# A change to a kernel

A Trainium2 kernel in raw Bass. Each change is traced through the code before it is run; then its result is given, and at the end why.

## The inputs

From the reference program:

~~~python
D_MODEL = 1024
BATCH = 1
SEQ = 1024
DEPTH = 1
DEC_BATCH = 8
DEC_SEQ = 8
PAST_LEN = 2048
PAGE_SIZE = 128
MLA_HEADS = 8
MLA_NOPE = 64
ROPE_DIM = 32
MLA_V = 64
Q_RANK = 256
KV_RANK = 128
RW_HEADS = 8
RW_HEAD_DIM = 64
RW_DIM = RW_HEADS * RW_HEAD_DIM
D_WLORA = 64
D_ALORA = 64
D_GLORA = 128
RW_COLS = 3 * RW_DIM + D_WLORA + D_ALORA + D_GLORA
D_MIX = MLA_HEADS * MLA_V + RW_DIM
IN_COLS = Q_RANK + KV_RANK + ROPE_DIM + RW_COLS
D_FF = 2816
ROPE_BASE = 10000.0
Q_BLOCK = 128
SM_SCALE = (MLA_NOPE + ROPE_DIM) ** -0.5
ALPHA = (2 * DEPTH) ** 0.25
BETA = (8 * DEPTH) ** -0.25
NEG = -1e30
LN_EPS = 1e-5
RMS_EPS = 1e-6
GN_EPS = 64e-5
kernel_name = 'hybrid_mla_rwkv7_macaron_deepnorm_step'
~~~

The reference program's inputs, by name, type and shape:

~~~text
x_prompt: float32 [1, 1024, 1024]
x_sample: float32 [8, 8, 1024]
cache_ckv: float32 [1, 160, 128, 128]
cache_krope: float32 [1, 160, 128, 32]
state_wkv: float32 [1, 8, 8, 64, 64]
state_shift: float32 [1, 8, 1792]
page_table: int32 [8, 16]
ln1_g: float32 [1, 1024]
ln1_b: float32 [1, 1024]
ffa_w_gate: float32 [1, 1024, 2816]
ffa_w_up: float32 [1, 1024, 2816]
ffa_w_down: float32 [1, 2816, 1024]
w_in: float32 [1, 1024, 2208]
q_norm_g: float32 [1, 256]
w_uq: float32 [1, 256, 8, 96]
kv_norm_g: float32 [1, 128]
w_uk: float32 [1, 128, 8, 64]
w_uv: float32 [1, 128, 8, 64]
shift_mu: float32 [1, 1792]
w0: float32 [1, 512]
w_lora_up: float32 [1, 64, 512]
a0: float32 [1, 512]
a_lora_up: float32 [1, 64, 512]
g_lora_up: float32 [1, 128, 512]
k_k: float32 [1, 512]
k_a: float32 [1, 512]
r_k: float32 [1, 8, 64]
lnx_g: float32 [1, 512]
lnx_b: float32 [1, 512]
w_out: float32 [1, 1024, 1024]
ln2_g: float32 [1, 1024]
ln2_b: float32 [1, 1024]
ffb_w_gate: float32 [1, 1024, 2816]
ffb_w_up: float32 [1, 1024, 2816]
ffb_w_down: float32 [1, 2816, 1024]
ln3_g: float32 [1, 1024]
ln3_b: float32 [1, 1024]
~~~

## The kernel

This version passes the check below. Parts that the changes do not touch are left out, as marked.

~~~python
import numpy as np
import concourse.bass as bass
from concourse import mybir
from contextlib import ExitStack
F32 = mybir.dt.float32
F32R = mybir.dt.float32r
I32 = mybir.dt.int32
ACT = mybir.ActivationFunctionType
ALU = mybir.AluOpType
AX = mybir.AxisListType
ds = bass.ds
D = 1024
P = 128
KD = D // P
# ... lines 15 to 19 left out
NT = NTP + 1
# ... lines 21 to 32 left out
def rows_of(t):
    return P if t < NTP else TS
# ... lines 35 to 40 left out
    def at(self, value):
        return value + self.base
# ... lines 43 to 47 left out
    def at(self, value):
        return self.sem.at(self.n + value)
class Chain:
    def __init__(self, sem):
        self.h, self.base, self.n, self.off = sem.h, sem.base, 0, 0
    def next(self):
        self.n += 1
        return self.off + self.n + self.base
# ... lines 56 to 63 left out
class LnSems:
    def __init__(self, nc, ctx):
# ... lines 66 to 68 left out
        self.scaled, self.gained, self.norm_made, self.gb_in = (sem(n) for n in ("scaled", "gained", "norm_made", "gb_in"))
        self.res_in = [sem(f"res_in{u}") for u in range(2)]
        self.stored = [sem(f"stored{u}") for u in range(ZS)]
class RowNorm:
    def __init__(self, nc, S, N, tiles, x_src, dst, g_dram, b_dram, bufs, half_sum):
        self.nc, self.S, self.N, self.tiles, self.x_src, self.dst = nc, S, N, tiles, x_src, dst
        self.g_dram, self.b_dram, self.half_sum = g_dram, b_dram, half_sum
        self.xt, self.zt, self.stats, self.mv, self.std, self.gb, self.bb = bufs
    def z(self, n):
        return self.zt[n % ZS][:rows_of(self.tiles[n]), :]
    def load_gains(self, sp):
        N = self.N
        sp.dma_start(self.gb, self.g_dram.to_broadcast([P, D])).then_inc(N.gb_in.h, 16)
        sp.dma_start(self.bb, self.b_dram.to_broadcast([P, D])).then_inc(N.gb_in.h, 16)
    def load_rows(self, sp, n):
        t, N = self.tiles[n], self.N
        if n >= 2:
            sp.wait_ge(N.z_made.h, N.z_made.at(2 * (n - 1)))
        sp.dma_start(self.xt[:rows_of(t), n % 2, :], self.x_src(t)).then_inc(N.res_in[n % 2].h, 16)
# ... lines 88 to 93 stand in the diff
        eng.wait_ge(q.h, q.at(16 * (n // ZS + 1)))
    def root(self, act, n):
        r, s, N = rows_of(self.tiles[n]), n % 2, self.N
        act.wait_ge(N.var_made.h, N.var_made.at(n + 1))
        self.nc.scalar.activation(self.std[:r, s, 0:1], self.mv[:r, s, 1:2], ACT.Sqrt, bias=self.S.ln_eps[:r, :]).then_inc(N.std_made.h, 1)
    def scale(self, act, n):
        r, s, z, N = rows_of(self.tiles[n]), n % 2, self.z(n), self.N
        act.wait_ge(N.scale_made.h, N.scale_made.at(n + 1))
        self.nc.scalar.activation(z, z, ACT.Identity, bias=self.std[:r, s, 1:2], scale=self.std[:r, s, 0:1]).then_inc(N.scaled.h, 1)
    def half(self, dve, chain, n, c):
        r, s, N = rows_of(self.tiles[n]), n % 2, self.N
        z, x, cols = self.z(n), self.xt[:r, s, :], slice(c * 512, (c + 1) * 512)
        if c == 0:
# ... lines 107 to 109 left out
            if n >= 2:
                dve.wait_ge(N.scaled.h, N.scaled.at(n - 1))
# ... lines 112 to 114 left out
        dve.wait_ge(chain.h, chain.next())
    def variance(self, dve, n):
        r, s, N = rows_of(self.tiles[n]), n % 2, self.N
        self.nc.vector.bn_aggr(self.mv[:r, s, :], self.stats[:r, s].rearrange("p a b -> p (a b)")).then_inc(N.var_made.h, 1)
    def inverse(self, dve, chain, n):
        r, s, N, std = rows_of(self.tiles[n]), n % 2, self.N, self.std
        dve.wait_ge(N.std_made.h, N.std_made.at(n + 1))
        self.nc.vector.reciprocal(std[:r, s, 0:1], std[:r, s, 0:1]).then_inc(chain.h, 1)
        dve.wait_ge(chain.h, chain.next())
        dve.wait_ge(N.var_made.h, N.var_made.at(n + 1))
        self.nc.vector.scalar_tensor_tensor(std[:r, s, 1:2], self.mv[:r, s, 0:1], -1.0, std[:r, s, 0:1], ALU.mult, ALU.mult).then_inc(
            N.scale_made.h, 1)
    def gain(self, dve, n):
        r, N = rows_of(self.tiles[n]), self.N
        z = self.z(n)[:, 0:D // 2]
        if n == 0:
            dve.wait_ge(N.gb_in.h, N.gb_in.at(32))
        dve.wait_ge(N.scaled.h, N.scaled.at(n + 1))
        self.nc.vector.tensor_tensor(z, z, self.gb[:r, 0:D // 2], ALU.mult).then_inc(N.gained.h, 1)
    def right(self, pool, chain, n):
        r, z, N = rows_of(self.tiles[n]), self.z(n), self.N
        if n == 0:
            pool.wait_ge(N.gb_in.h, N.gb_in.at(32))
        pool.wait_ge(N.scaled.h, N.scaled.at(n + 1))
        self.nc.gpsimd.tensor_tensor(z[:, D // 2:], z[:, D // 2:], self.gb[:r, D // 2:], ALU.mult).then_inc(chain.h, 1)
# ... lines 140 to 145 stand in the diff
PIECES = (((0, 512),), ((0, 288), (288, 288)))
HALF, LEFT, RIGHT = 544, 256, 288
NE = NF // 2
UNITS = 2 * NE
UP = 7 * UNITS
DSLOTS = 7 * NE
WSLOTS = DSLOTS + NE
SLOTS = UP + WSLOTS
# ... lines 154 to 157 left out
X_ORDER = (4, 0, 5, 1, 6, 2, 7, 3, 8)
# ... lines 159 to 165 left out
class FfnSems:
    def __init__(self, nc, ctx):
# ... lines 168 to 174 left out
        self.xraw_made, self.xs_made, self.xlo_made, self.slo_made = (sem(n) for n in ("xraw_made", "xs_made", "xlo_made", "slo_made"))
        self.t_made, self.w_hi, self.w_split, self.slot_done, self.o_done = (sem(n) for n in ("t_made", "w_hi", "w_split", "slot_done",
# ... lines 177 to 182 left out
        self.tok_hi, self.tok_lo, self.tok_done = Later(self.xhi_made, 3 * 5), Later(self.xlo_made, 3 * 5), Later(self.x_turned, NT)
# ... lines 184 to 187 left out
        self.scale_made, self.scaled, self.left_made, self.right_made = (sem(n) for n in ("scale_made", "scaled", "left_made",
                                                                                          "right_made"))
    def close(self):
        for s, n in ((self.x_turned, NT + 3), (self.xhi_made, 3 * 5 + 2), (self.shi_made, 4 * 5 + 4 * NE), (self.xraw_made, 5 + 4),
                     (self.xs_made, 4 * 5 + 4 * NE), (self.xlo_made, 3 * 5 + 2), (self.slo_made, 4 * 5 + 12), (self.t_made, 4 * UNITS + NT),
                     (self.w_hi, SLOTS), (self.w_split, SLOTS), (self.slot_done, UP + DSLOTS - LAST), (self.o_done, 4),
# ... lines 194 to 196 left out
                     (self.z_made, len(TAKEN)), (self.var_made, NT), (self.std_made, NT), (self.scale_made, NT), (self.scaled, NT),
# ... lines 198 to 212 left out
class FfnEnd:
    def __init__(self, Q, by_tile, row_scale, row_sum, row_norm, rows_right, store_rows):
        self.Q = Q
# ... lines 216 to 219 left out
    def split(self, eng):
        eng.wait_ge(self.Q.w_split.h, self.Q.w_split.at(SLOTS))
# ... lines 222 to 234 left out
def ffn(nc, S, blk, tag, x_src, wg, wu, wd, g_dram, b_dram, dst, scratch, before, last_stage):
    Q = S.ffn
# ... lines 237 to 239 left out
    with ExitStack() as ctx:
# ... lines 241 to 243 left out
        TB = sb("T", [P, 4 * 512])
# ... lines 245 to 270 left out
        ps = ctx.enter_context(nc.psum_tensor(f"ps_{tag}", [P, 8, 512], F32))
        T = TB[:].rearrange("p (j c) -> p j c", j=4)
        gb, bb = TB[:, :D], TB[:, D:2 * D]
# ... lines 274 to 366 left out
        def by_tile(pe, a):
            if a == 0:
                pe.wait_ge(Q.w_split.h, Q.w_split.at(SLOTS))
# ... lines 370 to 377 left out
        def scale(act, p):
            r, z = rows_of(ROWS[p]), z_of(ROWS[p])[:, edge(p):]
            act.wait_ge(Q.scale_made.h, Q.scale_made.at(p + 1))
            nc.scalar.activation(z, z, ACT.Identity, bias=std[:r, p % XS, 1:2], scale=std[:r, p % XS, 0:1]).then_inc(Q.scaled.h, 1)
# ... lines 382 to 385 left out
        def take(dve, name, a):
# ... lines 387 to 409 left out
            V.tensor_tensor(out, src, bank, ALU.add).then_inc(Q.z_made.h, 1)
        def half_stats(dve, chain, p, dh):
# ... lines 412 to 420 left out
            V.bn_stats(stats[:rows_of(t), p % XS, dh, :], z_half(t, dh)).then_inc(chain.h, 1)
            dve.wait_ge(chain.h, chain.next())
# ... lines 423 to 425 left out
        def inverse(dve, chain, p):
            r, s = rows_of(ROWS[p]), p % XS
            dve.wait_ge(Q.std_made.h, Q.std_made.at(p + 1))
            V.reciprocal(std[:r, s, 0:1], std[:r, s, 0:1]).then_inc(chain.h, 1)
            dve.wait_ge(chain.h, chain.next())
            dve.wait_ge(Q.var_made.h, Q.var_made.at(p + 1))
            V.scalar_tensor_tensor(std[:r, s, 1:2], mv[:r, s, 0:1], -1.0, std[:r, s, 0:1], ALU.mult, ALU.mult).then_inc(
                Q.scale_made.h, 1)
        def centred(dve, p):
# ... lines 435 to 438 left out
            V.scalar_tensor_tensor(z, z, mv[:r, s, 0:1], gb[:r, :edge(p)], ALU.subtract, ALU.mult).then_inc(Q.centred.h, 1)
        def left(dve, p):
# ... lines 441 to 443 left out
            V.scalar_tensor_tensor(z, z, std[:r, s, 0:1], bb[:r, :edge(p)], ALU.mult, ALU.add).then_inc(Q.left_made.h, 1)
# ... lines 445 to 453 left out
        def right(pool, chain, p):
            r, z = rows_of(ROWS[p]), z_of(ROWS[p])[:, edge(p):]
            pool.wait_ge(Q.scaled.h, Q.scaled.at(p + 1))
            nc.gpsimd.tensor_tensor(z, z, gb[:r, edge(p):], ALU.mult).then_inc(chain.h, 1)
            pool.wait_ge(chain.h, chain.next())
            nc.gpsimd.tensor_tensor(z, z, bb[:r, edge(p):], ALU.add).then_inc(Q.right_made.h, 1)
# ... lines 460 to 463 left out
        def _(sp):
            def load_x(k):
# ... lines 466 to 470 left out
                sp.dma_start(xin(k % 4)[:rows_of(t)], x_src(t)).then_inc(Q.x_in[k % 4].h, 16)
            def load_w(l):
                if l >= WB:
                    m = l - WB
                    last = 7 * (m // 2) + 6 if m < 2 * UNITS else UP + 2 * (m - 2 * UNITS) + 2
                    sp.wait_ge(Q.w_split.h, Q.w_split.at(last))
                out, arrived = wraw[:, l % WB, :], Q.w_in[l % WB].h
                if l < 2 * UNITS:
                    u, g = divmod(l, 2)
                    src, out = up[u % 2][:, :, u // 2 + g * NE, :], out.rearrange("p (k c) -> p k c", c=P)
                    sp.dma_start(out, src).then_inc(arrived, 16)
                elif l < 2 * UNITS + NE:
                    sp.dma_start(out.rearrange("p (a c) -> p a c", a=2), down[:, :, l - 2 * UNITS, :]).then_inc(arrived, 16)
                else:
                    for a in range(2):
                        i, j = divmod(2 * (l - 2 * UNITS - NE) + a + NE, NE)
                        src = {1: t_dram[3, j], 2: down[:, 0, NE + j, :], 3: down[:, 1, NE + j, :], 4: t_dram[0, j], 5: t_dram[1, j],
                               6: t_dram[2, j]}[i]
                        if i in (1, 4, 5, 6):
                            sp.wait_ge(Q.d_out.h, Q.d_out.at(16 * NE))
                        sp.dma_start(out[:, a * 512:(a + 1) * 512], src).then_inc(arrived, 16)
# ... lines 492 to 563 left out
            for s in range(DSLOTS):
# ... lines 565 to 574 left out
                if s == 22:
                    sp.wait_ge(Q.w_split.h, Q.w_split.at(UP))
                    sp.dma_start(gb, g_dram.to_broadcast([P, D])).then_inc(Q.gb_in.h, 16)
                    sp.dma_start(bb, b_dram.to_broadcast([P, D])).then_inc(Q.gb_in.h, 16)
# ... lines 579 to 587 left out
        def _(pe):
            def turn(k):
# ... lines 590 to 592 left out
                if before is None and j in (2, 3):
                    pe.wait_ge(Q.xlo_made.h, Q.xlo_made.at(3 * (j - 2) + (1 if k % 2 == 0 else 3)))
                if before is not None and j in (1, 2):
                    pe.wait_ge(Q.xlo_made.h, Q.xlo_made.at(3 * (j - 1) + (1 if k % 2 == 0 else 3)))
                if q == 0:
                    pe.wait_ge(Q.xlo_made.h, Q.xlo_made.at(3 * 3))
# ... lines 599 to 606 left out
            def up_slot(u, i):
                n = 7 * u + i
                if u == 0 and i in (0, 2):
                    pe.wait_ge(Q.xlo_made.h, Q.xlo_made.at(12 + {0: 2, 2: 3}[i]))
                elif u == 0 and i != 6:
                    if i == 1:
                        pe.wait_ge(Q.xlo_made.h, Q.xlo_made.at(15))
# ... lines 614 to 631 left out
                pe.wait_ge(Q.w_split.h, Q.w_split.at(n + 1))
# ... lines 633 to 680 left out
            def down_slot(i, j):
                pe.wait_ge(Q.w_split.h, Q.w_split.at(weights_of(i, j) + (2 if i == 0 else 1)))
# ... lines 683 to 688 left out
                        down_bank_free(i, a)
                    last = down_part(pe, i, j, a)
                if tokens and j < NE - 1:
                    last = token_part(i, j)
                last.then_inc(Q.product_done.h, 1)
            pe.wait_ge(S.const_ready.h, S.const_ready.at(1))
            if before is not None:
# ... lines 696 to 703 stand in the diff
            for i in range(7):
                for j in range(NE if i < 6 else NE - LAST):
                    down_slot(i, j)
            if last_stage:
                for a in range(4):
                    by_tile(pe, a)
        @blk.scalar
        def _(act):
            def copy(out, src):
                return nc.scalar.activation(out, src, ACT.Copy)
            def x_parts(j, first=None, second=None):
                q = ITEMS[j]
                a11, a12, a21, a22 = quadrants(q)
                act.wait_ge(Q.x_turned.h, Q.x_turned.at(min(2 * j + 1, NT)))
                if before is None and j in (2, 3):
                    act.wait_ge(Q.slo_made.h, Q.slo_made.at(4 * (j - 1)))
                if before is not None and j in (1, 2):
                    act.wait_ge(Q.slo_made.h, Q.slo_made.at(4 * j))
                if before is not None:
                    before.item(act, j)
                copy(sums(q, 2), a21).then_inc(Q.xraw_made.h, 1)
                for i, src in ((6, a22), (0, a11), (2, a12)):
                    if i == 0:
                        act.wait_ge(Q.x_turned.h, Q.x_turned.at(min(2 * j + 2, NT)))
                    copy(item_of(q, i, 0), src).then_inc(Q.xhi_made.h, 1)
# ... lines 729 to 735 stand in the diff
            def fill(n):
                wait_source(act, n)
                if n >= WC:
                    wait_weight_slot(act, n - WC)
                if before is not None and n in (WC - 2, WC - 1):
                    act.wait_ge(Q.slo_made.h, Q.slo_made.at(4 * 4))
                copy(W[:, n % WC, 0, :], source(n)).then_inc(Q.w_hi.h, 1)
# ... lines 743 to 873 left out
        def _(dve):
            chain = Chain(S.dve_chain)
            def x_parts(j, first=None, second=None):
                q = ITEMS[j]
                a11, a12, _, a22 = quadrants(q)
                made = Q.xs_made
                def low_part(i, src):
                    V.tensor_tensor(item_of(q, i, 1), src, item_of(q, i, 0).bitcast(F32), ALU.subtract).then_inc(Q.xlo_made.h, 1)
                dve.wait_ge(Q.xraw_made.h, Q.xraw_made.at(j + 1))
                dve.wait_ge(Q.xhi_made.h, Q.xhi_made.at(3 * j + (1 if q else 3)))
                V.tensor_tensor(sums(q, 0), sums(q, 2), a22, ALU.add).then_inc(made.h, 1)
                low_part(6, a22)
                if first is not None:
                    first()
                dve.wait_ge(made.h, made.at(4 * j + 1))
# ... lines 889 to 897 stand in the diff
                low_part(2, a12)
            def weight_sum(u, j):
                if j == 0 and u == 0:
                    dve.wait_ge(Q.slo_made.h, Q.slo_made.at(12))
                elif j == 0:
                    dve.wait_ge(Q.w_split.h, Q.w_split.at(7 * u))
                for g in range(2):
                    l = 2 * u + g
# ... lines 906 to 912 left out
            def fill(n):
# ... lines 914 to 920 left out
                V.tensor_tensor(W[:, n % WC, 1, :], source(n), W[:, n % WC, 0, :].bitcast(F32), ALU.subtract).then_inc(Q.w_split.h, 1)
            def add_first(u, j):
                dve.wait_ge(Q.snap_made.h, Q.snap_made.at(3 * u + j + 1))
                V.tensor_tensor(snap[:, j, :], snap[:, j, :], snap[:, 0, :], ALU.add).then_inc(chain.h, 1)
                dve.wait_ge(chain.h, chain.next())
            def combine(u, j):
# ... lines 927 to 936 left out
                V.tensor_tensor(out, part, pair_bank(bank), ALU.add).then_inc(made.h, 1)
# ... lines 938 to 946 left out
            def hidden_sums(e, part):
# ... lines 948 to 950 left out
                if part == 0:
                    dve.wait_ge(Q.h_made.h, Q.h_made.at(4 * e + 4))
                    V.tensor_tensor(s1, q[1], q[3], ALU.add).then_inc(Q.hs_made.h, 1)
# ... lines 954 to 966 left out
            def token_sum(name, dh, bank):
# ... lines 968 to 973 left out
                V.tensor_tensor(z, z, low[:TS, dh, :], ALU.add).then_inc(chain.h, 1)
                dve.wait_ge(chain.h, chain.next())
                V.tensor_tensor(z, z, ps[:TS, bank, :], ALU.add).then_inc(Q.z_made.h, 1)
# ... lines 977 to 1059 left out
        def _(pool):
# ... lines 1061 to 1068 left out
            def add_sum(t, dh, a):
                z = z_half(t, dh)
                G_.tensor_tensor(z, z, usum[:, a, :], ALU.add).then_inc(Q.added.h, 1)
            def sums_low(n, parts):
                q = ITEMS[n]
                for m in parts:
                    j = (3, 1, 4, 5)[m]
                    pool.wait_ge(Q.shi_made.h, Q.shi_made.at(4 * n + m + 1))
                    G_.tensor_tensor(item_of(q, j, 1), sums(q, m), item_of(q, j, 0).bitcast(F32), ALU.subtract).then_inc(Q.slo_made.h, 1)
# ... lines 1078 to 1137 left out
def in_projection(nc, S, blk, before, x_src, w_in, A, rope_tab, prep, pend, bon, lat, shift_out, ckv_out, krope_out, sems, late, first):
# ... lines 1139 to 1141 left out
    with ExitStack() as ctx:
# ... lines 1143 to 1175 left out
        ps = ctx.enter_context(nc.psum_tensor("ps_pj", [P, 8, 512], F32))
        x_in, w_arrived = [sem(f"x_in{u}") for u in range(XN)], [sem(f"w_in{u}") for u in range(WR)]
        x_turned, xhi_made, xlo_made = sem("x_turned"), sem("xhi_made"), sem("xlo_made")
        w_hi, w_split, step_done, c_done = sem("w_hi"), sem("w_split"), sem("step_done"), sem("c_done")
# ... lines 1180 to 1235 left out
        def _(sp):
            def load_x(n):
# ... lines 1238 to 1240 left out
                sp.dma_start(xin[:rows_of(n), n % XN, :], x_src(n)).then_inc(x_in[n % XN].h, 16)
            def load_w(s):
                if s >= 2 * NSEQ:
                    return
                if s >= WR:
                    sp.wait_ge(w_split.h, w_split.at(s - WR + 1))
                c = SEQ[s % NSEQ]
                if isinstance(c, tuple):
                    src = wM[:, 2 * c[1]:2 * c[1] + 2, :]
                    dst = wraw[:, s % WR, :2 * MLA_COLS].rearrange("p (k c) -> p k c", k=2)
                else:
                    src, dst = wT[:, :, c, :], wraw[:, s % WR, :].rearrange("p (k c) -> p k c", c=P)
                sp.dma_start(dst, src).then_inc(w_arrived[s % WR].h, 16)
# ... lines 1254 to 1281 left out
        def _(pe):
            def turn(n):
                pe.wait_ge(x_in[n % XN].h, x_in[n % XN].at(16 * (n // XN + 1)))
                if n in (2, 3):
                    pe.wait_ge(xlo_made.h, xlo_made.at(n - 1))
                if n in (4, 5):
                    pe.wait_ge(t1_made.h, t1_made.at(RWS))
                if n >= 6:
                    pe.wait_ge(xlo_made.h, xlo_made.at(n - 1))
# ... lines 1291 to 1294 left out
            def m_step(b, j):
                s = b * NSEQ + j
                pe.wait_ge(w_split.h, w_split.at(s + 1))
# ... lines 1298 to 1310 left out
            def c_step(b, i):
                s, r = b * NSEQ + i, rw_step(b, i)
                pe.wait_ge(w_split.h, w_split.at(s + 1))
# ... lines 1314 to 1367 left out
            for b in range(2):
# ... lines 1369 to 1382 left out
                pe.wait_ge(xlo_made.h, xlo_made.at(4 + 5 * b))
# ... lines 1384 to 1565 left out
        def _(dve):
            chain = Chain(S.dve_chain)
            V = nc.vector
            def x_lo(n):
                dve.wait_ge(xhi_made.h, xhi_made.at(n + 1))
                c = x_cols(n)
                V.tensor_tensor(xlo[:, :, c], turn_view(n), xhi[:, :, c].bitcast(F32), ALU.subtract).then_inc(xlo_made.h, 1)
# ... lines 1573 to 1579 left out
            def squares(b):
                for n, t in enumerate(BLOCKS[b]):
                    r = rows_of(t)
                    dve.wait_ge(c32_made.h, c32_made.at(t + 1))
                    for h, (o, w) in enumerate(((0, QR), (QR, KVR))):
# ... lines 1585 to 1589 left out
                        else:
                            last.then_inc(chain.h, 1)
                            dve.wait_ge(chain.h, chain.next())
            def inverse_roots(b):
# ... lines 1594 to 1596 left out
                dve.wait_ge(chain.h, chain.next())
            def normed(t):
# ... lines 1599 to 1607 left out
                V.tensor_tensor(nrm[:r, s, QR + KVR:], rot[:r, s, 0, :], rot[:r, s, 1, :], ALU.add).then_inc(nrm_made.h, 1)
# ... lines 1609 to 1635 left out
            def decays(b, p):
# ... lines 1637 to 1640 left out
                V.tensor_tensor_scan(cs[:, :n], scan_mask[:, :n], sig[:, p, :n], 0.0, ALU.mult, ALU.add).then_inc(chain.h, 1)
                dve.wait_ge(chain.h, chain.next())
# ... lines 1643 to 1647 left out
                dve.wait_ge(chain.h, chain.next())
                V.tensor_tensor(dm[:, :n], dd[:, :n], sig[:, p, :n], ALU.subtract).then_inc(dm_made.h, 1)
            def keys(b, p):
# ... lines 1651 to 1656 left out
                dve.wait_ge(chain.h, chain.next())
# ... lines 1658 to 1681 left out
            def finish(b, p):
# ... lines 1683 to 1685 left out
                dve.wait_ge(chain.h, chain.next())
# ... lines 1687 to 1691 left out
                dve.wait_ge(chain.h, chain.next())
# ... lines 1693 to 1708 left out
            V.tensor_scalar(omu[:], mu[:], -1.0, 1.0, ALU.mult, ALU.add).then_inc(omu_made.h, 1)
            V.tensor_scalar(oka[:], vecs[:, 3, :], -1.0, 1.0, ALU.mult, ALU.add).then_inc(omu_made.h, 1)
# ... lines 1711 to 1872 left out
            return ctx.enter_context(nc.sbuf_tensor(f"{name}_pi", shape, F32, side="right"))
# ... lines 1874 to 1898 left out
def mla_prompt(nc, S, blk, lat, A, y_mla, inputs, sems, before, late, first):
    QD = HD + ROPE
    used = first.used
    with ExitStack() as ctx:
# ... lines 1903 to 1913 left out
        ps = ctx.enter_context(nc.psum_tensor("ps_mp", [P, 8, 512], F32))
# ... lines 1915 to 1921 left out
        def heads(eng, body, before=None):
# ... lines 1923 to 2073 left out
        def _(dve):
# ... lines 2075 to 2081 left out
            def maxima(h, i):
# ... lines 2083 to 2085 left out
                nc.vector.tensor_tensor(diag, diag, causal[:], ALU.add).then_inc(chain.h, 1)
# ... lines 2087 to 2184 left out
def mla_sample(nc, S, blk, lat, I, y_mla, sems, before, finished, used, group0):
    QD = HD + ROPE
    M = H * NQ
    with ExitStack() as ctx:
# ... lines 2189 to 2202 left out
        ps = ctx.enter_context(nc.psum_tensor("ps_ms", [P, 8, 512], F32))
# ... lines 2204 to 2400 left out
        def _(dve):
# ... lines 2402 to 2405 left out
            def maxima(p):
# ... lines 2407 to 2412 left out
                V.tensor_tensor(new, new, causal8[:], ALU.add).then_inc(chain.h, 1)
                dve.wait_ge(chain.h, chain.next())
# ... lines 2415 to 2417 left out
                dve.wait_ge(chain.h, chain.next())
                V.reduce_max(m[:, u, :], mx[:, u, :], AX.X).then_inc(chain.h, 1)
                dve.wait_ge(chain.h, chain.next())
# ... lines 2421 to 2429 left out
            dve.wait_ge(chain.h, chain.next())
            V.tensor_tensor(rot[:, :, hi], q[:, :, lo], table(1, hi), ALU.mult).then_inc(chain.h, 1)
            dve.wait_ge(chain.h, chain.next())
            V.tensor_tensor(q, q, table(0, slice(0, ROPE)), ALU.mult).then_inc(chain.h, 1)
            dve.wait_ge(chain.h, chain.next())
            V.tensor_tensor(q, q, rot[:], ALU.add).then_inc(q_roped.h, 1)
# ... lines 2436 to 2438 left out
            for p in range(NPR):
# ... lines 2440 to 2443 left out
                dve.wait_ge(chain.h, chain.next())
                V.reciprocal(rl[:, u, :], rl[:, u, :]).then_inc(chain.h, 1)
                dve.wait_ge(chain.h, chain.next())
# ... lines 2447 to 2488 left out
            return ctx.enter_context(nc.sbuf_tensor(f"{name}_fg", shape, F32, side="right"))
# ... lines 2490 to 2496 left out
def rwkv(nc, S, blk, prep, pend, bon, state_wkv, A, y_rw, states_out, sems, before, finished, group0):
    NP = NTP
    W = 2 * CH
    with ExitStack() as ctx:
# ... lines 2501 to 2514 left out
        IF, Q = sb("IF", [P, H, W]), sb("Q", [P, H, W])
# ... lines 2516 to 2520 left out
        ps = ctx.enter_context(nc.psum_tensor("ps_rk", [P, 8, 512], F32))
# ... lines 2522 to 2535 left out
        var_made, root_made, inv_made, scaled = sem("var_made"), sem("root_made"), sem("inv_made"), sem("scaled")
# ... lines 2537 to 2571 left out
        def scale(act, g):
# ... lines 2573 to 2576 left out
            last.then_inc(scaled.h, 1)
        def variances(dve, chain, g):
# ... lines 2579 to 2584 left out
            dve.wait_ge(chain.h, chain.next())
# ... lines 2586 to 2588 left out
        def inverses(dve, chain, g):
            dve.wait_ge(root_made.h, root_made.at(g + 1))
            nc.vector.reciprocal(hsd[:, 0, :], hsd[:, 0, :]).then_inc(chain.h, 1)
            dve.wait_ge(chain.h, chain.next())
# ... lines 2593 to 2616 left out
        def _(pe):
# ... lines 2618 to 2716 left out
            def inverse(g):
                pe.wait_ge(f_made.h, f_made.at(g + 1))
                for h in range(H):
                    for k in range(2):
                        last = diag(ps[:, 4, h * W:(h + 1) * W], GD[:, h, 1], IF[:, h], k)
                last.then_inc(q_done.h, 1)
# ... lines 2723 to 2915 left out
        def _(act):
# ... lines 2917 to 2961 left out
            def inverse(g):
                act.wait_ge(q_done.h, q_done.at(g + 1))
                if g >= 1:
                    act.wait_ge(p_done.h, p_done.at(g))
                copy(Q[:].rearrange("p h c -> p (h c)"), ps[:, 4, :], ACT.Copy).then_inc(q_made.h, 1)
# ... lines 2967 to 3016 left out
        def _(dve):
# ... lines 3018 to 3039 left out
            def x_parts(g):
                dve.wait_ge(x_done.h, x_done.at(g + 1))
                if g >= 2:
                    dve.wait_ge(h_done.h, h_done.at(g - 1))
                V.tensor_tensor(X[:, g % 2], by_head(6).rearrange("p h (a c) -> p h a c", a=2), masks_of(3, 2), ALU.mult).then_inc(
                    x_made.h, 1)
            def power4(g):
# ... lines 3047 to 3050 left out
                V.tensor_tensor(M4[:, :, 0:2, :], by_head(6).rearrange("p h (a c) -> p h a c", a=2), L[:, :, 1:3, :], ALU.add).then_inc(
                    p4_made.h, 1)
            def power8(g):
                dve.wait_ge(p8_done.h, p8_done.at(g + 1))
                dve.wait_ge(p4_made.h, p4_made.at(g + 1))
                if not prompt(g):
                    dve.wait_ge(p_done.h, p_done.at(g))
                    V.tensor_tensor(Q[:], by_head(6)[:, :, :W], M4[:, :, 1, :], ALU.add).then_inc(p8_made.h, 1)
# ... lines 3059 to 3061 left out
                V.tensor_tensor(GI[:], by_head(6).rearrange("p h (a c) -> p h a c", a=2), M4[:, :, 1:3, :], ALU.add).then_inc(p8_made.h, 1)
            def corner(g):
# ... lines 3064 to 3066 left out
                V.tensor_tensor(IF[:], ps[:, 5, :].rearrange("p (h c) -> p h c", h=H), mask[:, 5:6, :].to_broadcast([P, H, W]),
                                ALU.add).then_inc(f_made.h, 1)
            def keys(g):
# ... lines 3070 to 3075 left out
                V.tensor_tensor(HR[:, g % 2].rearrange("p h (s t) -> p h s t", s=2), ends_of(by_head(4)), ends_of(KK[:, g % 2]),
                                ALU.add).then_inc(h_made.h, 1)
            def transitions(g, hf):
# ... lines 3079 to 3082 left out
                V.tensor_tensor(T[:, 2 * hf:2 * hf + 2].rearrange("p c q v -> p (c q) v"), by_head(2)[:, :, CH:96], one, ALU.add).then_inc(
                    t_made.h, 1)
            def reads(g, hf):
# ... lines 3086 to 3088 left out
                R = pairs_in(g)[:, :, 0, :]
# ... lines 3090 to 3165 left out
        def _(pool):
# ... lines 3167 to 3172 left out
            def start_sums(g):
# ... lines 3174 to 3176 left out
                V.tensor_tensor(L[:, :, 2, :], X[:, g % 2, :, 0, :], mask[:, 5:6, :].to_broadcast([P, H, W]), ALU.add).then_inc(s1_made.h, 1)
# ... lines 3178 to 3183 left out
            def gated(g):
# ... lines 3185 to 3191 left out
                pool.wait_ge(scaled.h, scaled.at(g + 1))
                V.tensor_tensor(of, of, lg[:], ALU.mult).then_inc(chain.h, 1)
                pool.wait_ge(chain.h, chain.next())
                pool.wait_ge(chain.h, chain.next())
                V.tensor_tensor(of, of, lb[:], ALU.add).then_inc(chain.h, 1)
                pool.wait_ge(chain.h, chain.next())
                V.tensor_tensor(of, of, vb[:], ALU.add).then_inc(chain.h, 1)
                pool.wait_ge(chain.h, chain.next())
# ... lines 3200 to 3259 left out
def out_projection(nc, S, sems, before, y_mla, y_rw, w_out, x_src, g_dram, b_dram, dst):
    tiles = X_ORDER
    wdr = w_out.rearrange("(k p) c -> p k c", p=P)
    WS = 5
    with ExitStack() as ctx:
# ... lines 3265 to 3269 left out
        wlo = [sb("wlo0", [P, KD - 3, D], F32R)]
        whi = sb("whi", [P, KD, D], F32R)
        zt = [sb(f"zt{u}", [P, D]) for u in range(ZS - 1)]
        sb("gap2", [P, 256])
        wlo.append(sb("wlo1", [P, 3, D], F32R))
        sb("gap3", [P, 384 + 7 * 8 * LEFT])
        y = sb("y", [P, 2, D])
        yhi, ylo = sb("yhi", [P, 2, KD, P], F32R), sb("ylo", [P, 2, KD, P], F32R)
        xt = sb("xt", [P, 2, D])
        zt.append(sb("zt2", [P, D]))
        stats, mv, std = sb("stats", [P, 2, 2, 6]), sb("mv", [P, 2, 2]), sb("std", [P, 2, 2])
        gb, bb = wraw[:, 3472:3472 + D], wraw[:, 3472 + D:3472 + 2 * D]
        ps = ctx.enter_context(nc.psum_tensor("ps_wo", [P, 8, 512], F32))
    R = {n: Sem(nc, sems, "wo_" + n) for n in ("y_turned", "yhi", "ylo", "m_done", "w_hi", "w_split")}
    w_in = [Sem(nc, sems, f"wo_w_in{u}") for u in range(WS)]
    y_in = [Sem(nc, sems, f"wo_y_in{u}") for u in range(2)]
    N = LnSems(nc, sems)
    def raw(k):
        return wraw[:, k % WS * D:(k % WS + 1) * D]
# ... lines 3289 to 3294 left out
    def half_sum(dve, n, c, z, x):
        dve.wait_ge(R["m_done"].h, R["m_done"].at(2 * n + c + 1))
        if n == 0:
            before.values_read(dve, NGR - 2 + c)
        return nc.vector.scalar_tensor_tensor(z, x, ALPHA, ps[:rows_of(tiles[n]), out_bank(n) + c, :], ALU.mult, ALU.add)
    norm = RowNorm(nc, S, N, tiles, x_src, dst, g_dram, b_dram, (xt, zt, stats, mv, std, gb, bb), half_sum)
    def turned(n):
        return ps[:, 4:6, :].rearrange("p b (k c) -> p (b k) c", c=P)[:, :, :rows_of(tiles[n])]
    class End:
        def sync(self, sp, load_x):
            def rows_in(n):
                t, s = tiles[n], n % 2
                r, rows = rows_of(t), slice(t * P, t * P + rows_of(t))
                if n >= 2:
                    sp.wait_ge(R["y_turned"].h, R["y_turned"].at(n - 1))
# ... lines 3310 to 3312 left out
            def load_w(k):
                if k >= WS:
                    sp.wait_ge(R["w_split"].h, R["w_split"].at(k - WS + 1))
                sp.dma_start(raw(k), wdr[:, k, :]).then_inc(w_in[k % WS].h, 16)
            rows_in(0)
            before.inputs_read(sp)
            for k in range(WS):
                load_w(k)
# ... lines 3321 to 3334 stand in the diff
                if n + 2 < NT:
                    rows_in(n + 2)
                if n in (1, 3):
# ... lines 3338 to 3343 stand in the diff
        def weights_read(self, sp):
            sp.wait_ge(R["m_done"].h, R["m_done"].at(2 * NT))
        def last_row(self, sp):
            norm.store(sp, NT - 1)
        def row_stored(self, sp, n):
            norm.wait_stored(sp, n)
        def tensor(self, pe, turn_x):
            def turn(n):
                r, s = rows_of(tiles[n]), n % 2
# ... lines 3353 to 3355 left out
                if n >= 1:
                    pe.wait_ge(R["ylo"].h, R["ylo"].at(n))
                for k in range(KD):
                    last = nc.tensor.transpose(ps[:, 4 + k // 4, (k % 4) * P:(k % 4) * P + r], y[:r, s, k * P:(k + 1) * P],
                                               S.ident[:r, :r])
                last.then_inc(R["y_turned"].h, 1)
            before.last_group(pe, lambda eng: turn(0))
            for n in range(NT):
                r, s = rows_of(tiles[n]), n % 2
                pe.wait_ge(R["ylo"].h, R["ylo"].at(n + 1))
# ... lines 3366 to 3372 left out
                for step in range(2 * KD):
                    c, k = (step % 2, step // 2) if n == 0 else divmod(step, KD)
                    if n >= 2 and k == 0:
                        pe.wait_ge(N.z_made.h, N.z_made.at(2 * (n - 1) + c + 1))
                    if n == 0 and c == 0:
                        pe.wait_ge(R["w_split"].h, R["w_split"].at(k + 1))
                    for m, (a, b) in enumerate(((yhi, w_high_at), (yhi, w_low_at), (ylo, w_high_at))):
                        last = nc.tensor.matmul(ps[:r, out_bank(n) + c, :], a[:, s, k, :r], b(k)[:, c * 512:(c + 1) * 512],
                                                start=(k == 0 and m == 0), stop=(k == KD - 1 and m == 2))
                    if k == KD - 1:
                        last.then_inc(R["m_done"].h, 1)
                    if k == 3 and n < 3 and c == (1 if n == 0 else 0):
                        turn(n + 1)
                    if k == KD - 1 and c == 0 and 2 <= n < NT - 1:
                        turn_x(n - 2)
        def banks_free(self, pe):
            pe.wait_ge(N.z_made.h, N.z_made.at(2 * NT))
            pe.wait_ge(R["ylo"].h, R["ylo"].at(NT))
        def item(self, act, j):
            if j == 0:
                act.wait_ge(R["w_split"].h, R["w_split"].at(KD))
                before.rows_landed(act)
            if j == 2:
                act.wait_ge(R["m_done"].h, R["m_done"].at(2 * NT))
                norm.wait_stored(act, NT - 2)
                norm.wait_stored(act, NT - 3)
            if j == 3:
                act.wait_ge(N.z_made.h, N.z_made.at(2 * NT))
        def scalar(self, act, x_parts):
            def y_high(n):
                r, s = rows_of(tiles[n]), n % 2
                act.wait_ge(R["y_turned"].h, R["y_turned"].at(n + 1))
                if n >= 2:
                    act.wait_ge(R["m_done"].h, R["m_done"].at(2 * (n - 1)))
                nc.scalar.activation(yhi[:, s, :, :r], turned(n), ACT.Copy).then_inc(R["yhi"].h, 1)
            def w_high(k):
                act.wait_ge(w_in[k % WS].h, w_in[k % WS].at(16 * (k // WS + 1)))
                nc.scalar.activation(w_high_at(k), raw(k), ACT.Copy).then_inc(R["w_hi"].h, 1)
            def norm_rows(n):
                norm.root(act, n)
                norm.scale(act, n)
# ... lines 3414 to 3419 left out
            for k in range(4, KD):
# ... lines 3421 to 3424 left out
            for n in range(2, NT):
                if n in (5, 7):
                    x_parts(n // 2 - 2)
# ... lines 3428 to 3430 left out
            x_parts(2, lambda: norm.root(act, NT - 1), lambda: norm.scale(act, NT - 1))
        def vector(self, dve, chain, x_parts):
            def y_low(n):
                r, s = rows_of(tiles[n]), n % 2
                dve.wait_ge(R["yhi"].h, R["yhi"].at(n + 1))
                nc.vector.tensor_tensor(ylo[:, s, :, :r], turned(n), yhi[:, s, :, :r].bitcast(F32), ALU.subtract).then_inc(R["ylo"].h, 1)
            def w_low(k):
                dve.wait_ge(R["w_hi"].h, R["w_hi"].at(k + 1))
                nc.vector.tensor_tensor(w_low_at(k), raw(k), w_high_at(k).bitcast(F32), ALU.subtract).then_inc(R["w_split"].h, 1)
# ... lines 3440 to 3449 left out
            for k in range(6, KD):
# ... lines 3451 to 3453 left out
            for n in range(NT):
                norm.half(dve, chain, n, 0)
                if n in (3, 5):
                    x_parts(n // 2 - 1)
                norm.half(dve, chain, n, 1)
                norm.variance(dve, n)
                if n < NT - 1:
                    norm.inverse(dve, chain, n)
                if n + 2 < NT:
# ... lines 3463 to 3477 stand in the diff
        def sem(name):
            return Sem(nc, ctx, name)
        self.const_ready = sem("const_ready")
        self.dve_chain = sem("dve_chain")
        self.pool_chain = sem("pool_chain")
        self.ffn = FfnSems(nc, ctx)
        self.nrm_out = [sem(f"nrm_out{u}") for u in range(2)]
        self.attn_out = [sem(f"attn_out{u}") for u in range(2)]
# ... lines 3486 to 3490 left out
    def turn_ident(self, nc, unused, count):
        for _ in range(count):
            nc.tensor.transpose(unused, self.ident[:], self.ident[:])
def make_constants(nc, S, blk):
    @blk.gpsimd
    def _(pool):
        chain = Chain(S.pool_chain)
        nc.gpsimd.memset(S.ident[:], 0.0).then_inc(chain.h, 1)
        pool.wait_ge(chain.h, chain.next())
        nc.gpsimd.memset(S.ln_eps[:], LN_EPS).then_inc(chain.h, 1)
        pool.wait_ge(chain.h, chain.next())
        nc.gpsimd.memset(S.ln_eps4[:], 4 * LN_EPS).then_inc(chain.h, 1)
        pool.wait_ge(chain.h, chain.next())
        nc.gpsimd.memset(S.rms_eps[:], RMS_EPS).then_inc(chain.h, 1)
        pool.wait_ge(chain.h, chain.next())
        nc.gpsimd.memset(S.gn_eps[:], GN_EPS).then_inc(chain.h, 1)
        pool.wait_ge(chain.h, chain.next())
# ... lines 3508 to 3510 left out
def program(nc, A, O):
    def scratch(name, shape):
        return nc.dram_tensor(name, shape, F32, kind="Internal").ap()
    def tile_of(a):
        return lambda t: a[t * P:t * P + rows_of(t), :]
    def tiles_of(prompt, sample):
        return lambda t: prompt[t * P:(t + 1) * P, :] if t < NTP else sample[:, :]
    x1, x2 = scratch("x1", (T, D)), scratch("x2", (T, D))
# ... lines 3519 to 3523 left out
        S = Shared(nc, ctx)
# ... lines 3525 to 3593 left out
~~~

## The check

Each version is built for the chip and then run in the instruction-level simulator with its race detector on. The run must end, and the outputs must be finite and agree with the reference within bounds. A version can fail by a data race, a semaphore race, a deadlock, NaN or inf, wrong values, a read of memory that it has not written, or a refusal by the build. The simulator fills memory that was never written with NaN and refuses most reads of bytes that still belong to an earlier tile. The race detector takes semaphore waits and drains, with what follows from them, as order. Queue order serves between TensorE's matmuls and transposes, except in the row-tile case below; on another engine it does not order a compute instruction's write after an earlier compute instruction's read, whatever the distance. It also counts as data races, when nothing orders them, two engines on one PSUM bank and 32-partition quadrant, reads included; two matmuls from different row tiles of one tiling mode into one bank and quadrant; and two Pool instructions in which different Q7 cores both read or both write the same 16 partitions, the cores being counted from each operand's start partition. A wait on an engine's compute instruction covers its earlier compute instructions. Most reads of SBUF or PSUM bytes last written under another tensor's name are refused, padding included.

## Change 1, to the kernel above

~~~diff
--- before.py
+++ after.py
@@ -88,6 +88,7 @@
     def store(self, sp, n):
         N = self.N
         sp.wait_ge(N.norm_made.h, N.norm_made.at(n + 1))
+        sp.wait_ge(N.gained.h, N.gained.at(n + 1))
         sp.dma_start(self.dst(self.tiles[n]), self.z(n)).then_inc(N.stored[n % ZS].h, 16)
     def wait_stored(self, eng, n):
         q = self.N.stored[n % ZS]
@@ -140,6 +141,20 @@
         pool.wait_ge(chain.h, chain.next())
         pool.wait_ge(N.gained.h, N.gained.at(n + 1))
         self.nc.gpsimd.tensor_tensor(z, z, self.bb[:r, :], ALU.add).then_inc(N.norm_made.h, 1)
+    def left_half(self, dve, chain, n):
+        r, N = rows_of(self.tiles[n]), self.N
+        z = self.z(n)[:, 0:D // 2]
+        dve.wait_ge(N.scaled.h, N.scaled.at(n + 1))
+        self.nc.vector.tensor_tensor(z, z, self.gb[:r, 0:D // 2], ALU.mult).then_inc(chain.h, 1)
+        dve.wait_ge(chain.h, chain.next())
+        self.nc.vector.tensor_tensor(z, z, self.bb[:r, 0:D // 2], ALU.add).then_inc(N.gained.h, 1)
+    def right_half(self, pool, chain, n):
+        r, N = rows_of(self.tiles[n]), self.N
+        z = self.z(n)[:, D // 2:]
+        pool.wait_ge(N.scaled.h, N.scaled.at(n + 1))
+        self.nc.gpsimd.tensor_tensor(z, z, self.gb[:r, D // 2:], ALU.mult).then_inc(chain.h, 1)
+        pool.wait_ge(chain.h, chain.next())
+        self.nc.gpsimd.tensor_tensor(z, z, self.bb[:r, D // 2:], ALU.add).then_inc(N.norm_made.h, 1)
 XS, WB, WC, HR, HC, LAST = 5, 4, 8, 8, 8, 6
 WR = 3
 BLOCKS = ((0, 1, 2, 3), (4, 5, 6, 7, 8))
@@ -696,8 +711,12 @@
                 before.tensor(pe, turn)
                 before.banks_free(pe)
             for k in range(0 if before is None else 6, NT):
+                if before is not None and k == NT - 1:
+                    pe.wait_ge(Q.xlo_made.h, Q.xlo_made.at(3 * 3))
+                    S.turn_ident(nc, ps[:, 2, :P], 28)
                 turn(k)
-            S.turn_ident(nc, ps[:, 2, :P], 28)
+            if before is None:
+                S.turn_ident(nc, ps[:, 2, :P], 28)
             for u in range(UNITS):
                 for i in range(7):
                     up_slot(u, i)
@@ -729,7 +748,7 @@
                 if first is not None:
                     first()
                 for m, i in enumerate((3, 1, 4, 5)):
-                    if m == 1 and second is not None:
+                    if m == 0 and second is not None:
                         second()
                     act.wait_ge(Q.xs_made.h, Q.xs_made.at(4 * j + m + 1))
                     copy(item_of(q, i, 0), sums(q, m)).then_inc(Q.shi_made.h, 1)
@@ -889,9 +908,9 @@
                 dve.wait_ge(Q.xhi_made.h, Q.xhi_made.at(3 * j + 2))
                 V.tensor_tensor(sums(q, 1), sums(q, 0), a11, ALU.subtract).then_inc(made.h, 1)
                 V.tensor_tensor(sums(q, 2), a11, sums(q, 2), ALU.subtract).then_inc(made.h, 1)
-                low_part(0, a11)
                 if second is not None:
                     second()
+                low_part(0, a11)
                 dve.wait_ge(made.h, made.at(4 * j + 2))
                 dve.wait_ge(Q.xhi_made.h, Q.xhi_made.at(3 * j + 3))
                 V.tensor_tensor(sums(q, 3), a12, sums(q, 1), ALU.subtract).then_inc(made.h, 1)
@@ -3321,14 +3340,15 @@
             rows_in(1)
             before.store(sp, NGR - 4)
             before.store(sp, NGR - 3)
+            load_w(WS)
             before.store_states(sp)
             before.products(sp)
-            for k in range(WS, KD):
+            for k in range(WS + 1, KD):
                 load_w(k)
             for n in range(NT):
                 norm.load_rows(sp, n)
                 if n == 0:
-                    sp.wait_ge(R["w_split"].h, R["w_split"].at(KD))
+                    sp.wait_ge(R["w_split"].h, R["w_split"].at(WS))
                     norm.load_gains(sp)
                 if n >= 2:
                     norm.store(sp, n - 2)
@@ -3338,6 +3358,8 @@
                     before.store(sp, NGR - 2 + n // 2)
                 if n == 5:
                     before.landed(sp)
+                if n == 2:
+                    sp.wait_ge(R["w_split"].h, R["w_split"].at(KD))
                 if 2 <= n < NT - 1:
                     load_x(n - 2)
             norm.store(sp, NT - 2)
@@ -3463,15 +3485,14 @@
                     y_low(n + 2)
                 if n < NT - 1:
                     norm.gain(dve, n)
-            x_parts(2, lambda: norm.inverse(dve, chain, NT - 1), lambda: norm.gain(dve, NT - 1))
+            x_parts(2, lambda: norm.inverse(dve, chain, NT - 1), lambda: norm.left_half(dve, chain, NT - 1))
         def pool(self, pool, chain, sums_low):
             for n in range(NT - 1):
                 if n in (3, 5):
                     sums_low(n // 2 - 1, range(4))
                 norm.right(pool, chain, n)
-            sums_low(2, range(2))
-            norm.right(pool, chain, NT - 1)
-            sums_low(2, range(2, 4))
+            norm.right_half(pool, chain, NT - 1)
+            sums_low(2, range(4))
     return End()
 class Shared:
     def __init__(self, nc, ctx):
~~~

### Trace

1. The diff in order.
 - `store` adds a wait on `gained` at n+1.
 - `left_half` (DVE) and `right_half` (Pool) are new. Each does gain then bias on 512 columns of z, through its own chain, and ends in `gained` or `norm_made`.
 - PE, second FFN: before `turn(8)` there is a wait for `xlo_made` 9 and 28 identity transposes into bank 2. The old place stays only for `before is None`.
 - ACT `x_parts`: `second()` moves from m==1 to m==0. DVE `x_parts`: `second()` moves ahead of `low_part(0, a11)`.
 - SP: `load_w(5)` moves ahead of `store_states` and `products`. The wait before `load_gains` drops from `w_split` 8 to 5, and a wait for 8 stands at n==2.
 - DVE's last row uses `left_half`. Pool's last row uses `right_half`, then `sums_low(2, range(4))`.

2. `gained` and `norm_made` totals, with NT = 9. For n = 0..7 `gain` gives one each, and `left_half` gives the ninth, so `gained` = 9. `norm_made` gets 8 from `right` and one from `right_half`, 9. For n<8 the added store wait is already implied, because Pool waits `gained` n+1 before its bias add. For n = 8 it is needed: Pool no longer waits for DVE. `last_row` calls `norm.store(sp, NT - 1)`, which waits for both, so the DMA reads both finished halves.

3. Chain counts. `right_half` makes one Pool chain increment and one `next()`, as `right` does. `left_half` adds one DVE increment paired with one `next()`. `inverse` before it has waited its own increment out, so no two values can be confused. How the chain's base carries to the next stage is in left-out lines; `Chain` counts in `self.n`, so the total follows the calls.

4. Last row, data. `scale` on ACT writes all of z and increments `scaled` to 9. Both new functions wait for 9. DVE then touches columns 0..511 and Pool 512..1023 over the same 64 rows: disjoint bytes. The dependent second operation on each side waits on the chain. On Pool both operands start at the same partition, so each Q7 core keeps its own 16. Neither new function waits `gb_in`, but row 0 made both engines wait for 32, and `gain`/`right` ran before on the same queues. Operands are SBUF fp32 tensors, legal on both engines.

5. Could the moved callbacks form a cycle? For j = 2, ACT does `xraw`, three `xhi` copies, `root` (needs `var_made` 9, given by DVE before `x_parts`), then `scale` (needs `scale_made` 9). DVE reaches `inverse` after `xraw_made` 3, `xhi_made` 7 or 9 and `low_part(6)`. None of these needs `shi_made` or the ACT code after `scale`. `inverse` needs `std_made` 9, already issued by ACT. DVE then makes sums 1 and 2 and waits `scaled` 9, which ACT can give without sums. After that ACT's waits for `xs_made` 9, 10, 11 are met; 12 comes after `left_half`. No cycle.

6. Pool: `right_half` waits `scaled` 9 ahead of all item 2 sums. ACT's own wait before item 2 is `slo_made` 8, from items 0 and 1, which Pool gives at n = 3 and 5. DVE's `scaled` path uses no item 2 `slo_made`. Pool then waits `shi_made` 9..12, given later by ACT. Closed by the order `norm.right_half(...)`, `sums_low(2, range(4))`.

7. Who now protects `gb`/`bb` from reuse? The left half of `bb` is newly read last by DVE, not Pool. A later writer ordered by `slo_made` 12 sees Pool's sum 3 of item 2, which follows `shi_made` 12, which follows `xs_made` 12, made by DVE after `left_half`. So that wait, and the fill's wait for 16, cover the DVE read. `stored` covers it as well, through `gained`. `xlo_made` 8 and 9 also come after `left_half`.

8. `xlo_made` numbering: `low_part` still runs 6, 0, 2, so counts 7, 8, 9 mean the same products for item 2.

9. PE identities into bank 2. Before them come `banks_free` (`z_made` 18, `ylo` 9), `turn(6)`, `turn(7)`, and the wait for `xlo_made` 9. Is an item's data in bank 2? The passing code wrote bank 2 after `turn(8)` with no wait for the readers of items 3 and 4 in between, so neither may live there without a collision in that version. Items 0 to 2 have been read: `xlo_made` 9 follows `xhi_made` 9 and the DVE sums. The out projection's banks are read before `z_made` 18. The new wait equals the one `turn` makes for q==0, and item 2's low parts do not need `turn(8)`: they need `x_turned` 6. No deadlock, and these transposes, whose inputs all start at partition 0, are ordered on one queue.

10. SP gains. `gb` is `wraw` columns 3472..4495, `bb` 4496..5519. Raw slots are 1024 wide: slot 3 is 3072..4095, slot 4 is 4096..5119. k = 3 and 4 use them; k = 5, 6, 7 use slots 0, 1, 2, up to column 3071. So `w_split` 5 covers both readers of slots 3 and 4: the DVE subtraction itself and, through `w_hi`, the ACT copy. Loads 3 and 4 have landed too, since `w_high` waited for `w_in`. Loads 5..7 in flight do not overlap. Columns 5120..5519 lie outside the slots; what lived there before is in left-out lines.

11. `load_x(0)` at n==2 previously followed `w_split` 8; the new wait stands right before it. `load_rows(1)` and `rows_in(2)`, `rows_in(3)` run earlier than before, but `rows_in` waits `y_turned` and writes y, and `load_rows(1)` writes the second `xt` slot, not `wraw`. Its former tenant is in left-out lines; `before.products(sp)` precedes it.

12. `load_w(5)` waits `w_split` 1, meaning k = 0 is split, and writes slot 0, which k = 0 already owned. Load 0 was issued earlier, so its data arrives. A deadlock would need ACT or DVE to await the state store before splitting k = 0. Their early split order is left out, and no printed line shows such a wait: `rows_landed` and `landed` come much later. `store_states` and `products` still follow on SP.

13. Weighing: the riskiest new access is the gains DMA into slots 3 and 4 at `w_split` 5, closed by `raw(k)` with `k % WS` and loads 5..7 in slots 0..2. Next is the last row's split, closed by the added `gained` wait in `store`. What remains open is hidden placement and the early `load_w(5)` wait. No printed line leads to a failure, so the forecast is a pass.

Verdict before the run: it passes the check (chance of passing: 81 in 100).

### Result

The version passed the check.

## Why change 1 passed

A near version failed with a data race:

~~~text
PsumBankConflict: PSUM bank conflict (core 0): PE WRITE(ps_b) and the earlier Activation READ(ps_b) both use PSUM bank 2, partitions 0-31, and nothing orders them: the earlier instruction is Activation instruction #1282 and engine PE is only synchronized with Activation instructions through #1281.
Prior Instruction I-30768 : ACT Activation wait:S[wo_stored0]>=48 out=[dt.float32@T_b_set+1024:[[2048, 128], [1, 512]]] in=[dt.float32@ps_b_set+1024:[[4096, 128], [1, 512]], 0, 1, 0] func=ActivationFunctionType.Copy  update:S[ff_xraw_made]++1
[cut]
~~~

From that version to this one:

~~~diff
--- before.py
+++ after.py
@@ -713,4 +713,5 @@
             for k in range(0 if before is None else 6, NT):
                 if before is not None and k == NT - 1:
+                    pe.wait_ge(Q.xlo_made.h, Q.xlo_made.at(3 * 3))
                     S.turn_ident(nc, ps[:, 2, :P], 28)
                 turn(k)
~~~

The easiest place to break was the 28 identity transposes, moved ahead of `turn(8)`. They write `ps[:, 2, :P]`, which is PSUM bank 2.

The near version's message names the other party. It is an Activation copy from `ps_b_set+1024`, 512 fp32 per bank and so bank 2, that increments `ff_xraw_made`. It waits for `wo_stored0` at 48, which is `norm.wait_stored(act, NT - 3)`: row 6, slot 0, 16 * 3. `item` issues that wait only for j == 2, so the copy is item 2's `copy(sums(q, 2), a21)`.

The only differing line is `pe.wait_ge(Q.xlo_made.h, Q.xlo_made.at(3 * 3))`. Each item adds three to `xlo_made`, so 9 is item 2's last low part. DVE issues item 2's parts after `xraw_made` at 3, so a wait for 9 implies that the copy has ended. Without the line PE knew Activation only through #1281, and the reader is #1282.

Before the change the transposes followed `turn(8)`. The same wait under `q == 0` likely protected them there, since the lines that fix q are left out.

The deciding rule is in the message and in the Trainium skill's PSUM page: a TensorE write and a ScalarE read may not overlap on one bank and quadrant.

On a chip. No chip run of this version is shown, and a pass in the simulator leaves that open.

The trace in hindsight. Step 9 decided it: it asked who reads bank 2 before the moved transposes and closed items 0 to 2 with `xlo_made` 9. It did not identify item 2's `a21` copy as the live reader, and step 13 ranked the gains DMA as riskier, while the near run failed at bank 2.

Recounted: item 2's low parts are 7, 8, 9; its sums 9 to 12; slots 3 and 4 span columns 3072 to 5119.

Step 9 inferred from the earlier order that items 3 and 4 stay out of bank 2. Steps 3, 10, 11 and 12 rested partly on left-out lines: chain base, columns 5120 to 5519, the former tenant of `xt`, and the early split order. The pass settles these doubts for the simulator.

To carry over. When warm-up transposes into a PSUM bank move ahead of a call that contains waits, list the other engines' last reads and writes of that bank and check that a wait implying them now stands before the transposes.
